# A change to a kernel

A Trainium2 kernel in Tile for eight cores. Each change is traced through the code before it is run; then its result is given, and at the end why.

## The inputs

From the reference program:

~~~python
D_MODEL = 2048
BATCH = 1
SEQ = 256
DEPTH = 1
RET_HEADS = 8
RET_QK_DIM = 128
RET_V_DIM = 256
RET_CHUNK = 128
RET_ROPE_BASE = 10000.0
SWA_Q_HEADS = 32
SWA_KV_HEADS = 8
SWA_HEAD_DIM = 64
SWA_WINDOW = 128
SWA_BLOCK = 128
D_FF = 5632
NORM_EPS = 1e-6
NEG_INF = -1e30
RET_QK_W = RET_HEADS * RET_QK_DIM
RET_V_W = RET_HEADS * RET_V_DIM
SWA_Q_W = SWA_Q_HEADS * SWA_HEAD_DIM
SWA_KV_W = SWA_KV_HEADS * SWA_HEAD_DIM
IN_SIZES = [RET_QK_W, RET_QK_W, RET_V_W, RET_V_W, SWA_Q_W, SWA_KV_W, SWA_KV_W, D_MODEL, D_MODEL]
IN_WIDTH = sum(IN_SIZES)
IN_SPLITS = [int(v) for v in np.cumsum(IN_SIZES)[:-1]]
N_MOD = 9
kernel_name = 'hybrid_retention_swa_macaron_adaln'
_drawn_inputs = setup_float32
def setup_float32(seed: int = 0) -> dict:
    key = jax.random.key(0)
    ks = jax.random.split(key, 18)
    f32 = jnp.float32
    D = D_MODEL
    def nrm(k, shape, scale):
        return jax.random.normal(k, shape, f32) * scale
    return {
        'x': nrm(ks[0], (BATCH, SEQ, D), 1.0),
        'c': nrm(ks[1], (BATCH, D), 1.0),
        'w_ada': nrm(ks[2], (DEPTH, D, N_MOD * D), 0.5 * D ** -0.5),
        'b_ada': nrm(ks[3], (DEPTH, N_MOD * D), 0.01),
        'norm_ffn1': 1.0 + nrm(ks[4], (DEPTH, D), 0.02),
        'w_ffn1_gu': nrm(ks[5], (DEPTH, D, 2 * D_FF), D ** -0.5),
        'w_ffn1_down': nrm(ks[6], (DEPTH, D_FF, D), D_FF ** -0.5),
        'norm_mix': 1.0 + nrm(ks[7], (DEPTH, D), 0.02),
        'w_in': nrm(ks[8], (DEPTH, D, IN_WIDTH), D ** -0.5),
        'w_ret_branch': nrm(ks[9], (DEPTH, RET_V_W, D), RET_V_W ** -0.5),
        'w_swa_branch': nrm(ks[10], (DEPTH, SWA_Q_W, D), SWA_Q_W ** -0.5),
        'w_out': nrm(ks[11], (DEPTH, D, D), D ** -0.5),
        'sinks': nrm(ks[12], (DEPTH, SWA_Q_HEADS), 1.0),
        'norm_ffn2': 1.0 + nrm(ks[13], (DEPTH, D), 0.02),
        'w_ffn2_gu': nrm(ks[14], (DEPTH, D, 2 * D_FF), D ** -0.5),
        'w_ffn2_down': nrm(ks[15], (DEPTH, D_FF, D), D_FF ** -0.5),
        'norm_final': 1.0 + nrm(ks[16], (D,), 0.02),
    }
def setup_float32(seed=0):
    import zlib
    import numpy as np
    out = dict(_drawn_inputs(seed))
    spreads = {}
    factors = {'b_ada': 6.85,
     'norm_ffn1': 8.0,
     'norm_mix': 8.0,
     'sinks': 64.0,
     'norm_ffn2': 21.86,
     'norm_final': 8.57}
    for name, (base, spread) in spreads.items():
        noise = np.random.default_rng([zlib.crc32(name.encode()), seed]).standard_normal(out[name].shape)
        drawn = base * np.exp(spread * noise) if base else spread * noise
        out[name] = __import__('jax').numpy.asarray(drawn.astype(out[name].dtype))
    for name, factor in factors.items():
        out[name] = (out[name] * factor).astype(out[name].dtype)
    return out
def setup_inputs():
    return {k: jnp.asarray(v).astype(jnp.bfloat16) for k, v in setup_float32(0).items()}
~~~

## The kernel

This version passes the check below. Parts that the changes do not touch are left out, as marked.

~~~python
import ml_dtypes
import numpy as np
import concourse.bass as bass
import concourse.tile as tile
from concourse import mybir
BF = mybir.dt.bfloat16
F32 = mybir.dt.float32
ACTF = mybir.ActivationFunctionType
ALU = mybir.AluOpType
AX = mybir.AxisListType
GROUPS = [list(range(8))]
D = 2048
EPS = 1e-6
W_IN_OFF = dict(rq=0, rk=1024, rv=2048, rg=4096, sq=6144, sk=8192, sv=8704, lr=9216, ls=11264)
# ... lines 15 to 25 left out
def _tables():
# ... lines 27 to 31 left out
    rope = np.stack([cos, sin], 1).astype(np.float32)
# ... lines 33 to 45 left out
    mask = np.stack([prev, cur], 1).astype(ml_dtypes.bfloat16)
    return rope, dm, mask
def kernel(tc, ins, outs):
# ... lines 49 to 51 left out
    rope_d = nc.inline_tensor(rope_np, name="rope_tab")
    dm_d = nc.inline_tensor(dm_np, name="dm_tab")
    mask_d = nc.inline_tensor(mask_np, name="mask_tab")
    ident_d = nc.inline_tensor(np.eye(128).astype(ml_dtypes.bfloat16), name="ident_tab")
    bulk = []
    def load(dst, src):
        i = nc.sync.dma_start(out=dst, in_=src)
        n = 2
        for d in dst.shape:
            n *= d
        queued = 0
        for prev, size in reversed(bulk):
            if queued >= QUEUED_BYTES:
                tc.add_manual_dep(
                    i.ins, prev.ins.name,
                    mybir.DependencyInfo(mybir.DependencyClass.Sync, mybir.DependencyReason.DATA),
                    reason="pace")
                break
            queued += size
        bulk.append((i, n))
    from contextlib import ExitStack
    es = ExitStack()
    with es:
        wp = es.enter_context(tc.sbuf_pool(name="wp", bufs=1))
        cp = es.enter_context(tc.sbuf_pool(name="cp", bufs=1))
        tp = es.enter_context(tc.sbuf_pool(name="tp", bufs=1))
        accp = es.enter_context(tc.psum_pool(name="accp", bufs=6))
        mp = es.enter_context(tc.psum_pool(name="mp", bufs=2))
        es.enter_context(tc.manual_schedule(engines={mybir.EngineType.PE, mybir.EngineType.SP, mybir.EngineType.DVE, mybir.EngineType.Activation}))
        def acc(dt=F32, n=512):
            return accp.tile([128, n], dt, tag="acc", name="acc")
        def misc(dt=F32, n=512):
# ... lines 84 to 89 stand in the diff
        nc.scalar.dma_start(out=cst[:], in_=ins["c"][0, :].rearrange("(k p) -> k p", p=128))
# ... lines 91 to 96 stand in the diff
        nc.gpsimd.memset(eps_f[:], EPS * D / 128)
        xc = cp.tile([128, 2, 256], BF, tag="qhl0", name="xc")
        nc.sync.dma_start(out=xc[:], in_=ins["x"][0, :, bass.ds(pid * 256, 256)].rearrange("(h p) f -> p h f", p=128))
        def load_ada(j, tag, k0=0, k1=16):
            if j not in ada_t:
                ada_t[j] = wp.tile([128, 16, 256], BF, tag=tag, name=f"ada{j}")
            for k in range(k0, k1, 4):
                n = 4
                load(ada_t[j][:, k:k + n, :],
                     ins["w_ada"][0, 128 * k:128 * (k + n), bass.ds(pid * 256 + 2048 * j, 256)]
                     .rearrange("(k p) f -> p k f", p=128))
        ada_t = {}
        load_ada(1, "C1", 0, 8)
        stackb = cp.tile([10, 256], BF, tag="khh", name="stackb")
        nc.sync.dma_start(out=stackb[0:9, :], in_=ins["b_ada"][0, :].rearrange("(j f) -> j f", j=9)[:, bass.ds(pid * 256, 256)])
        nc.sync.dma_start(out=stackb[9:10, :], in_=ins["norm_ffn1"][0:1, bass.ds(pid * 256, 256)])
        load_ada(1, "C1", 8, 16)
        load_ada(0, "C0")
        stack = cp.tile([48, 128], BF, name="stack")
        for i, nm in enumerate(["norm_mix", "norm_ffn2", "norm_final"]):
            src = ins[nm]
            src = src[:] if len(src.shape) == 1 else src[0, :]
            nc.scalar.dma_start(out=stack[16 * i:16 * i + 16, :], in_=src.rearrange("(k p) -> k p", p=128))
        def load_gu(w, tag, cs=range(4), tags=None):
            ts = []
# ... lines 122 to 133 stand in the diff
        def dn_cols(ts):
            return lambda k, ct: ts[ct // 4][:, k, (ct % 4) * 128:(ct % 4 + 1) * 128]
        def pad_dn(ts):
            for t in ts:
                nc.vector.memset(t[64:128, 5, :], 0.0)
        def load_dn(w, tags, name):
            ts = []
            for c in range(4):
                t = wp.tile([128, 6, 512], BF, tag=tags[c], name=f"{name}{c}")
                for k0, k1 in ((0, 3), (3, 5)):
                    load(t[:, k0:k1, :], w[0, k0 * 128:k1 * 128, c * 512:(c + 1) * 512]
                         .rearrange("(k p) f -> p k f", p=128))
                load(t[0:64, 5, :], w[0, 640:704, c * 512:(c + 1) * 512])
                ts.append(t)
            return ts
        gu1 = load_gu(ins["w_ffn1_gu"], "A", range(0, 1))
        def rsqrt(v, n, p=128, fill=()):
            I32 = mybir.dt.int32
            t = tp.tile([128, 16], I32, tag="nti", name="nti")
            y = tp.tile([128, 16], F32, tag="ny", bufs=2, name="ny")
            a = tp.tile([128, 16], F32, tag="na", name="na")
            t, y, a = t[0:p, 0:n], y[0:p, 0:n], a[0:p, 0:n]
            fill = list(fill)
            def other():
                if fill:
                    fill.pop(0)()
            nc.vector.tensor_scalar(t, v.bitcast(I32), 1, None, ALU.logical_shift_right)
            other()
            nc.vector.tensor_scalar(y.bitcast(I32), t, -1.0, float(0x5F376908), ALU.mult, ALU.add)
            for k in (1.5008789, 1.5000006):
                other()
                nc.vector.tensor_tensor(a, y, y, ALU.mult)
                other()
                nc.vector.scalar_tensor_tensor(a, a, -0.5, v, ALU.mult, ALU.mult)
                other()
                nc.vector.scalar_tensor_tensor(y, a, k, y, ALU.add, ALU.mult)
            while fill:
                other()
            return y
        mod_own = cp.tile([128, 9, 2], F32, name="mod_own")
        b_own = cp.tile([128, 10, 2], F32, name="b_own")
        def warm_pe(n):
# ... lines 176 to 182 stand in the diff
                    mm(ps[:, 2 * c:2 * c + 2], ada_t[j][:, kt, c * 128:(c + 1) * 128],
# ... lines 184 to 191 stand in the diff
            nc.vector.tensor_copy(src[:], mod_own[:, j0:j0 + n, :].rearrange("p j c -> p (j c)"))
            cc.remote_dma_broadcast_einops(mod_dst[j0][:], src[:], remote_sem=sem, repeat="R p f -> S p R f")
        def modx_recv(cc, sem, j0, n):
            dst = mod_dst[j0]
            cc.wait_inc(sem, 16, acquire=[dst[:]])
# ... lines 197 to 203 stand in the diff
            return t
        def flat(t):
            return t[:]
        first_in_bank = {}
        def nosync(a, b):
            tc.add_manual_dep(a.ins, b.ins.name,
# ... lines 210 to 216 stand in the diff
                for t in range(11):
                    st = kt == 0 and t % 4 == 0
                    i = mm(banks[t // 4][:, (t % 4) * 128:(t % 4 + 1) * 128], gu_lhsT(t, ts[c], kk), rhs(kt),
                           start=st, stop=(kt == 15), skip_group_check=True)
                    if kt == 0:
                        if st:
                            first_in_bank[t // 4] = i
                        else:
                            nosync(i, first_in_bank[t // 4])
                if kk in hooks:
                    hooks[kk]()
        def gu_evac(banks):
            th = tp.tile([128, 768], F32, tag="big4a", name="th")
            nc.scalar.activation(th[:, 0:512], banks[0][:], ACTF.Tanh, scale=0.5)
            nc.scalar.activation(th[0:128, 512:640], banks[1][:, 0:128], ACTF.Tanh, scale=0.5)
            nc.scalar.activation(th[0:64, 640:768], banks[1][0:64, 128:256], ACTF.Tanh, scale=0.5)
            s = tp.tile([128, 768], F32, tag="big4b", name="s")
            act = tp.tile([128, 6, 128], BF, tag="act", bufs=2, name="act")
            nc.vector.memset(act[64:128, 5, :], 0.0)
            af = act[:].rearrange("p k t -> p (k t)")
            nc.vector.scalar_tensor_tensor(s[:, 0:512], th[:, 0:512], 1.0, banks[0][:], ALU.add, ALU.mult)
            nc.vector.scalar_tensor_tensor(s[:, 512:640], th[:, 512:640], 1.0, banks[1][:, 0:128], ALU.add, ALU.mult)
            nc.vector.scalar_tensor_tensor(s[0:64, 640:768], th[0:64, 640:768], 1.0, banks[1][0:64, 128:256],
                                           ALU.add, ALU.mult)
            nc.vector.tensor_mul(af[:, 0:256], s[:, 0:256], banks[1][:, 256:512])
            nc.vector.tensor_mul(af[:, 256:640], s[:, 256:640], banks[2][:, 0:384])
            nc.vector.tensor_mul(af[0:64, 640:768], s[0:64, 640:768], banks[1][64:128, 128:256])
            return act
        def partial(cc, sems, dst, wfn, rhs, nk, hooks={}):
            src = tp.tile([128, 8, 16, 16], BF, tag="rsrc", bufs=2, name="rsrc")
            for b in range(4):
                bank = acc()
                for i in range(4):
                    ct = 4 * b + i
                    for k in range(nk):
                        mm(bank[:, i * 128:(i + 1) * 128], wfn(k, ct), rhs(k), start=(k == 0), stop=(k == nk - 1))
                iv = bank[:].rearrange("p (c s t) -> p c s t", c=4, s=8)
                ov = src[:, :, 4 * b:4 * b + 4, :].rearrange("p s c t -> p c s t")
                if b % 2:
                    nc.scalar.activation(ov, iv, ACTF.Copy)
                else:
                    nc.vector.tensor_copy(ov, iv)
                if b == 2:
                    scatter(cc, sems[0], src, dst, 0, 12)
                if b == 3:
                    scatter(cc, sems[1], src, dst, 12, 16)
                if b in hooks:
                    hooks[b]()
        def actf(act):
            return lambda k: act[:, k, :]
        def scatter(cc, sem, src, dst, c0, c1):
            d = dst[:, :, c0 * 16:c1 * 16]
            cc.remote_dma_broadcast_einops(d, src[:, :, c0:c1, :].rearrange("p s c t -> p s (c t)"), remote_sem=sem,
                                           rearrange="R p S f -> S p R f")
            cc.wait_inc(sem, 16, acquire=[d])
        def gather(cc, sem, src, dst):
            cc.remote_dma_broadcast_einops(dst[:], src, remote_sem=sem, repeat="R p f -> S p R f")
            cc.wait_inc(sem, 16, acquire=[dst[:]])
# ... lines 275 to 278 left out
        def reduce_residual(dst, gate, res, name, tag):
            ps = misc()
            for a, b in ((0, 192), (192, 256)):
                for r in range(8):
                    mm(ps[:, a:b], ident[:], dst[:, r, a:b], start=(r == 0), stop=(r == 7))
            t = tp.tile([128, 16, 16], F32, tag="t1k", bufs=4, name="rr")
            nc.vector.tensor_tensor(t[:], ps[:, 0:256].rearrange("p (c t) -> p c t", c=16), b_ct(gate), ALU.mult)
            x1 = cp.tile([128, 16, 16], F32, tag=tag, name=name)
            nc.vector.tensor_tensor(x1[:], t[:], res, ALU.add)
            return x1
        sums = {}
        def sq_sum(x1):
            sq = tp.tile([128, 16, 16], F32, tag="t1k", bufs=4, name="sq")
            nc.vector.tensor_tensor(sq[:], x1[:], x1[:], ALU.mult)
            ss = tp.tile([128, 16], F32, tag="ss", name="ss")
            nc.vector.tensor_reduce(ss[:], sq[:].rearrange("p c t -> p t c"), AX.X, ALU.add)
            sums[id(x1)] = ss
        def stat(x1, fill=()):
            ss = sums.pop(id(x1))
# ... lines 298 to 304 stand in the diff
            return u
        def modulated(u, rs, shift):
            h = tp.tile([128, 16, 16], BF, tag="hs", name="hs")
            nc.vector.tensor_tensor(u[:], u[:], b_t(rs), ALU.mult)
            nc.vector.tensor_tensor(h[:], u[:], b_ct(shift), ALU.add)
            return h
        rdst = [cp.tile([128, 8, 256], BF, name=f"rdst{h}") for h in range(2)]
        hdst = [cp.tile([128, 8, 256], BF, tag=f"hdst{h}", name=f"hdst{h}") for h in range(2)]
        def hk(h, kt):
            return hdst[h][:].rearrange("p r (c t) -> p r c t", c=16)[:, :, kt, :]
        sdst = cp.tile([128, 8, 2], F32, name="sdst")
        h0T = wp.tile([128, 2, 8, 256], BF, tag="B2", name="h0T")
        with tc.collective(replica_groups=GROUPS, shared_outs=[sdst[:], h0T[:]], sems=3) as cc:
            S = cc.sems
# ... lines 319 to 321 left out
            nc.vector.scalar_tensor_tensor(sqj[:, 1, :], xc[:, 1, :], 1.0, xc[:, 1, :], ALU.mult, ALU.mult,
                                           accum_out=xss[:, 1:2])
            gather(cc, S[0], xss[:], sdst)
            ps = misc(BF, 1024)
            nc.tensor.transpose(ps[:, 0:16], cst[:, :], ident[0:16, 0:16])
            cf = cp.tile([128, 16], F32, name="cf")
            nc.vector.tensor_copy(cf[:], ps[:, 0:16])
# ... lines 329 to 331 left out
            nc.vector.tensor_scalar(cs[:], cth[:], 0.5, 0.5, ALU.mult, ALU.add)
            nc.vector.tensor_tensor(cs[:], cs[:], cf[:], ALU.mult)
# ... lines 334 to 337 left out
            nc.vector.tensor_reduce(ssum[:], sdst[:].rearrange("p r h -> p h r"), AX.X, ALU.add)
            xms = cp.tile([128, 2], F32, name="xms")
            nc.vector.tensor_scalar(xms[:], ssum[:], 1.0 / D, EPS, ALU.mult, ALU.add)
            xrs = rsqrt(xms[:], 2)
            dg = [cp.tile([128, 2, 128], BF, tag=f"qk{h}", name=f"dg{h}") for h in range(2)]
            for h in range(2):
                nc.vector.tensor_scalar(dg[h][:, 0, :], ident[:], xrs[:, h:h + 1], None, ALU.mult)
                nc.vector.scalar_tensor_tensor(dg[h][:, 1, :], ident[:], xrs[:, h:h + 1], dg[h][:, 0, :],
                                               ALU.mult, ALU.subtract)
# ... lines 347 to 349 left out
            nc.vector.tensor_copy(b_own[:].rearrange("p j c -> p c j"),
                                  psb[:, 0:32].rearrange("p (c j) -> p c j", c=2)[:, :, 0:10])
            ada_mm(1)
            gs1 = cp.tile([128, 2], F32, name="gs1")
            nc.vector.scalar_tensor_tensor(gs1[:], mod_own[:, 1, :], 1.0, b_own[:, 9, :], ALU.add, ALU.mult)
            ada_mm(0)
# ... lines 356 to 361 left out
            for h in range(2):
                hs0 = cp.tile([128, 2, 128], BF, tag=f"sg{h}", name=f"hs0{h}")
                for c in range(2):
                    src = xnp[h][:, c * 128:(c + 1) * 128]
                    if h:
                        nc.scalar.activation(hs0[:, c, :], src, ACTF.Identity, bias=mod_own[:, 0, c:c + 1],
                                             scale=gs1[:, c:c + 1])
                    else:
                        nc.vector.tensor_scalar(hs0[:, c, :], src, gs1[:, c:c + 1], mod_own[:, 0, c:c + 1],
                                                ALU.mult, ALU.add)
                cc.remote_dma_broadcast_einops(h0T[:, h], hs0[:].rearrange("p c t -> p (c t)"),
                                               remote_sem=S[1 + h], repeat="R p f -> S p R f")
                cc.wait_inc(S[1 + h], 16, acquire=[h0T[:, h]])
        gu1 += load_gu(ins["w_ffn1_gu"], "A", range(1, 2))
        xs_in = tp.tile([32, D], BF, tag="big4b", name="xs_in")
        for h in range(2):
            nc.sync.dma_start(out=xs_in[16 * h:16 * h + 16, :],
                              in_=ins["x"][0, bass.ds(pid * 16 + 128 * h, 16), :])
        gu1 += load_gu(ins["w_ffn1_gu"], "A", range(2, 4))
        x1s = []
# ... lines 382 to 390 stand in the diff
            banks = [[acc() for _ in range(3)] for _ in range(2)]
            acts = []
            for c in range(4):
                for h in range(2):
# ... lines 395 to 400 stand in the diff
                    vecs = cp.tile([128, 48], F32, name="vecs")
                    nc.vector.tensor_copy(vecs[:], ps[:, 0:48])
                    g_mix, g_n2, g_fin = (vecs[:, 16 * i:16 * i + 16] for i in range(3))
                    ps = misc(BF, 1024)
                    for ct in range(16):
                        nc.tensor.transpose(ps[:, ct * 32:(ct + 1) * 32], xs_in[:, ct * 128:(ct + 1) * 128],
                                            ident[0:32, 0:32])
                    x_res = [cp.tile([128, 16, 16], F32, tag=f"xa{h}", name=f"x_res{h}") for h in range(2)]
                    for h in range(2):
                        nc.vector.tensor_copy(
# ... lines 411 to 426 stand in the diff
            for nm, off, w in (("rk", 128, 128), ("rq", 0, 128), ("sk", 1280, 64), ("sq", 1024, 256),
                               ("rv", 1344, 256), ("sv", 1600, 64), ("rg", 256, 256), ("lr", 512, 256),
                               ("ls", 768, 256)):
                for c in range(4):
# ... lines 431 to 454 stand in the diff
            vs = [cp.tile([128, 448], BF, name=f"v{h}") for h in range(2)]
            for h in range(2):
# ... lines 457 to 464 stand in the diff
            gather(cc, S[6], hh[:].rearrange("p c t -> p (c t)"), hdst[0])
            nsum1(1)
            sq_sum(x1s[1])
            u = scaled(x1s[1], gs2[:])
# ... lines 469 to 474 stand in the diff
                for q in range(4):
                    load(t[:, 4 * q:4 * q + 4, :],
                         ins[nm][0, 512 * q:512 * q + 512, :].rearrange("(k p) f -> p k f", p=128))
                wb.append(t)
            wo = wp.tile([128, 2, D], BF, tag="C2", name="wo")
            for k in range(2):
                for q in range(2):
                    load(wo[:, k, 1024 * q:1024 * q + 1024],
                         ins["w_out"][0, k * 128:(k + 1) * 128, 1024 * q:1024 * q + 1024])
            load_ada(5, "E0")
            load_ada(6, "E1")
            load_ada(7, "B1")
# ... lines 487 to 490 left out
            def proj(bank, slot, h, lhs):
                for kt in range(16):
                    mm(bank[:, slot * 128:(slot + 1) * 128], lhs(win[kt // 4], kt % 4), hk(h, kt),
                       start=(kt == 0), stop=(kt == 15))
            def mix_qk(h):
                b = acc()
                proj(b, 0, h, lambda w, k: w[:, k, 0:128])
                proj(b, 1, h, lambda w, k: w[:, k, 128:256])
                ta = tp.tile([128, 2, 128], F32, tag="t1k", bufs=4, name="ra")
                tb = tp.tile([128, 2, 128], F32, tag="t1k", bufs=4, name="rb")
                bv = b[:, 0:256].rearrange("p (a t) -> p a t", a=2)
                def tab(i, lo, hi):
                    return rope[lo:hi, i, h * 128:(h + 1) * 128].unsqueeze(1).to_broadcast([hi - lo, 2, 128])
                return [
                    lambda: nc.vector.tensor_tensor(tb[0:64], bv[64:128], tab(1, 64, 128), ALU.mult),
                    lambda: nc.vector.tensor_tensor(tb[64:128], bv[0:64], tab(1, 0, 64), ALU.mult),
                    lambda: nc.vector.tensor_tensor(ta[:], bv, tab(0, 0, 128), ALU.mult),
                    lambda: nc.vector.tensor_tensor(qk[h][:], ta[:], tb[:], ALU.add),
                ]
            def mix_s(h):
                bk = acc()
                proj(bk, 0, h, lambda w, k: w[:, k, 1280:1408])
                ks_ = slice(h * 128, (h + 1) * 128)
                nc.vector.tensor_copy(khh[0:64, ks_], bk[0:64, 0:128])
                nc.vector.tensor_tensor(kl0[0:64, ks_], bk[0:64, 0:128], khh[0:64, ks_], ALU.subtract)
                nc.scalar.activation(khh[64:128, ks_], bk[0:64, 0:128], ACTF.Copy)
                b = acc()
                proj(b, 0, h, lambda w, k: w[:, k, 1024:1152])
                proj(b, 1, h, lambda w, k: w[:, k, 1152:1280])
                bq = b[:, 0:256].rearrange("p (a t) -> p a t", a=2)
                qv = qhl[h][:].rearrange("p (c o) t -> p c o t", o=2)
                for o in range(2):
                    nc.scalar.activation(qv[0:64, :, o, :], bq[64 * o:64 * o + 64], ACTF.Copy)
                for o in range(2):
                    nc.vector.tensor_tensor(qv[64:128, :, o, :], bq[64 * o:64 * o + 64], qv[0:64, :, o, :], ALU.subtract)
            def mix_hc(h):
                hc = tp.tile([128, 16, 128], BF, tag="big4b", name="hc")
                dve = []
                for q in range(4):
                    o = hc[:, 4 * q:4 * q + 4, :].rearrange("p c (r t) -> p c r t", r=8)
                    i = hdst[h][:].rearrange("p r (c t) -> p c r t", c=16)[:, 4 * q:4 * q + 4]
                    if q % 2:
                        dve.append(lambda o=o, i=i: nc.vector.tensor_copy(o, i))
# ... lines 534 to 537 left out
            def mix_v(h):
                b = acc()
                hc = st["hc", h]
                for kt in range(16):
                    mm(b[:, 0:320], hc[:, kt, :], win[kt // 4][:, kt % 4, 1344:1664], start=(kt == 0), stop=(kt == 15))
                nc.scalar.activation(vs[h][:, 0:256], b[:, 0:256], ACTF.Copy)
                nc.vector.tensor_copy(vs[h][:, 320:384], b[:, 256:320])
            def mix_g(h):
                b = acc()
                proj(b, 0, h, lambda w, k: w[:, k, 256:384])
                proj(b, 1, h, lambda w, k: w[:, k, 384:512])
                thg = tp.tile([128, 2, 128], F32, tag="t1k", bufs=4, name="thg")
                bv = b[:, 0:256].rearrange("p (a t) -> p a t", a=2)
                nc.scalar.activation(thg[:], bv, ACTF.Tanh, scale=0.5)
                nc.vector.scalar_tensor_tensor(sg[h][:], thg[:], 1.0, bv, ALU.add, ALU.mult)
            def mix_l(h, mid=None):
                b = acc()
                for i in range(4):
                    proj(b, i, h, lambda w, k, i=i: w[:, k, 512 + 128 * i:640 + 128 * i])
                    if i == 1 and mid is not None:
                        mid()
                nc.scalar.activation(thl[h][:], b[:].rearrange("p (a t) -> p a t", a=4), ACTF.Tanh, scale=0.5)
            def ret_scores(h):
# ... lines 561 to 567 left out
                nc.vector.tensor_tensor(sT[:, lo:2, :], b[:, lo * 128:256].rearrange("p (a t) -> p a t", t=128),
                                        dm[:, lo:2, :], ALU.mult)
# ... lines 570 to 581 left out
            def ret_rms(h, fill=()):
                b, rss = st["ro", h]
                ms = tp.tile([128, 1], F32, tag="rms", name="rms")
                nc.vector.tensor_scalar(ms[:], rss[:], 4.0 / 256, 4.0 * EPS, ALU.mult, ALU.add)
                rs = rsqrt(ms[:], 1, fill=fill)
                ron = tp.tile([128, 256], BF, tag="ron", name="ron")
                nc.vector.tensor_scalar(ron[:], b[:, 0:256], rs, None, ALU.mult)
                st["ron", h] = ron
            def ret_norm(h):
                ps = misc(BF, 1024)
                for e in range(2):
                    nc.tensor.transpose(ps[:, e * 128:(e + 1) * 128], st["ron", h][:, e * 128:(e + 1) * 128], ident[:])
                nc.vector.tensor_tensor(osrc[h][:, 0:2, :], ps[:, 0:256].rearrange("p (a t) -> p a t", a=2), sg[h][:],
                                        ALU.mult)
            def swa_logits(h):
                nk = h + 1
                mx = tp.tile([128, 4], F32, tag="mx", name="mx")
                mv = mask[:, 2 - nk:2, :].rearrange("p a k -> p (a k)")
                bs = []
                for c in range(2):
# ... lines 602 to 609 left out
                    bs.append(bv)
                nm = tp.tile([128, 4], F32, tag="nm", name="nm")
                nc.vector.scalar_tensor_tensor(nm[:], mx[:], -0.125, nsink[:], ALU.mult, ALU.min)
                e = tp.tile([128, 4, nk * 128], F32, tag="big4a", name="e")
                den = tp.tile([128, 4], F32, tag="den", name="den")
                for j in range(4):
                    nc.scalar.activation(e[:, j, :], bs[j // 2][:, j % 2, :], ACTF.Exp, bias=nm[:, j:j + 1],
                                         scale=0.125, accum_out=den[:, j:j + 1])
                es_ = tp.tile([128, 4], F32, tag="es", name="es")
                nc.vector.tensor_tensor(es_[:], sink[:], nm[:], ALU.add)
                nc.scalar.activation(es_[:], es_[:], ACTF.Exp)
                st["sm", h] = e, den, es_
            def swa_p(h):
                nk = h + 1
                e, den, es_ = st["sm", h]
                nc.vector.tensor_tensor(den[:], den[:], es_[:], ALU.add)
# ... lines 626 to 628 left out
                for j in range(4):
                    if j < 2:
                        nc.vector.tensor_scalar(p[:, j, :], e[:, j, :], rec[:, j:j + 1], None, ALU.mult)
# ... lines 632 to 662 left out
                nc.scalar.activation(osrc[h][:, 2:4, :], b[:, 0:256].rearrange("p (a t) -> p a t", a=2), ACTF.Copy)
            for f in mix_hc(0):
                f()
            nc.vector.tensor_copy(sink[:], sink_b[:])
            nc.vector.tensor_scalar(nsink[:], sink_b[:], -1.0, None, ALU.mult)
# ... lines 668 to 687 stand in the diff
            for s in range(2):
                b = acc()
                for c in range(2):
                    for kt in range(16):
                        mm(b[:, c * 128:(c + 1) * 128], wb[s][:, kt, c * 128:(c + 1) * 128],
                           odst[h][:, kt // 2, (2 * s + kt % 2) * 128:(2 * s + kt % 2 + 1) * 128],
                           start=(kt == 0), stop=(kt == 15))
                def gate(b=b, s=s):
# ... lines 696 to 702 stand in the diff
            nc.vector.tensor_tensor(m[:], t[:, 0:2, :], t[:, 2:4, :], ALU.add)
# ... lines 704 to 710 stand in the diff
            mix_v(1)
            ret_scores(1)
            swa_logits(1)
            swa_p(1)
            mix_g(1)
            ret_out(1)
            mix_l(0, lambda: swa_tr(1))
            ret_rms(1)
            swa_pv(1)
            ret_norm(1)
            gather(cc, S[1], osrc[1][:].rearrange("p a t -> p (a t)"), odst[1])
            mA = ybranch(0)
            ada_mm(5)
            S = S2
            gate2 = cp.tile([128, 16], F32, name="gate2")
# ... lines 726 to 771 stand in the diff
            x3s = []
            def nsum3(h):
                x3s.append(reduce_residual(rdst[h], gate3[:], x2s[h][:], f"x3_{h}", f"xb{h}"))
            def fin_pre(h):
                nsum3(h)
                x3 = x3s[h]
                u = tp.tile([128, 16, 16], BF, tag="hs", name="uf")
                nc.vector.tensor_tensor(u[:], x3[:], b_ct(g_fin), ALU.mult)
                sq_sum(x3)
                return u
            def fin_norm(h, u):
                ss = sums.pop(id(x3s[h]))
                tps = []
                for g in range(2):
                    ps = acc(BF, 1024)
                    for i in range(8):
                        nc.tensor.transpose(ps[0:16, i * 128:(i + 1) * 128], u[:, 8 * g + i, :], ident[:])
                    tps.append(ps)
# ... lines 790 to 793 left out
                return tps, rsqrt(pm[0:16, 0:1], 1, 16)
            def fin_out(h, y):
                tps, rs = y
                yt = tp.tile([16, D], BF, tag="big4a", name="yrow")
                nc.scalar.activation(yt[:, 0:1024], tps[0][0:16, :], ACTF.Copy, scale=rs)
                nc.vector.tensor_scalar(yt[:, 1024:2048], tps[1][0:16, :], rs, None, ALU.mult)
                cc.remote_dma_broadcast_einops(fdst[h][:], yt[:], remote_sem=S[4 + h], repeat="R p f -> S (R p) f")
                cc.wait_inc(S[4 + h], 16, acquire=[fdst[h][:]])
            partial(cc, S[0:2], rdst[0], dn_cols(dn2), actf(acts2[0]), 6)
            ys = {}
            partial(cc, S[2:4], rdst[1], dn_cols(dn2), actf(acts2[1]), 6, {2: lambda: ys.update({0: fin_pre(0)})})
            fin_out(0, fin_norm(0, ys[0]))
            warm_pe(16)
# ... lines 807 to 810 left out
~~~

## The check

Each version is built for the chip and then run in the instruction-level simulator with its race detector on. The run must end, and the outputs must be finite and agree with the reference within bounds. A version can fail by a data race, a semaphore race, a deadlock, NaN or inf, wrong values, a read of memory that it has not written, or a refusal by the build. The simulator fills memory that was never written with NaN and refuses most reads of bytes that still belong to an earlier tile. Tile gives a tile its slot at its first write; tiles of one tag take their slots in the order in which the code first writes them, while other ready work may be reordered; a deadlock over slots is found when the kernel is built. The race detector takes semaphore waits and drains, with what follows from them, as order. Queue order serves between TensorE's matmuls and transposes, except in the row-tile case below; on another engine it does not order a compute instruction's write after an earlier compute instruction's read, whatever the distance. It also counts as data races, when nothing orders them, two engines on one PSUM bank and 32-partition quadrant, reads included; two matmuls from different row tiles of one tiling mode into one bank and quadrant; and two Pool instructions in which different Q7 cores both read or both write the same 16 partitions, the cores being counted from each operand's start partition. A wait on an engine's compute instruction covers its earlier compute instructions. Most reads of SBUF or PSUM bytes last written under another tensor's name are refused, padding included.

## Change 1, to the kernel above

~~~diff
--- before.py
+++ after.py
@@ -84,6 +84,8 @@
             return mp.tile([128, n], dt, tag="m", name="m")
         mm = nc.tensor.matmul
         pid = nc.sync.partition_id()
+        rope = cp.tile([128, 2, 256], F32, name="rope")
+        mask = cp.tile([128, 2, 128], BF, name="mask")
         warm = cp.tile([128, 1], F32, name="warm")
         nc.vector.memset(warm[:], 0.0)
         cst = cp.tile([16, 128], BF, name="cst")
@@ -91,6 +93,8 @@
         ident = cp.tile([128, 128], BF, name="ident")
         nc.scalar.dma_start(out=ident[:], in_=ident_d[:, :])
         nc.scalar.activation(warm[:], warm[:], ACTF.Tanh)
+        nc.gpsimd.dma_start(out=rope[:], in_=rope_d[:, :, :])
+        nc.gpsimd.dma_start(out=mask[:], in_=mask_d[:, :, :])
         ones_f = cp.tile([128, 128], F32, name="ones_f")
         nc.gpsimd.memset(ones_f[:], 1.0 / D)
         eps_f = cp.tile([128, 16], F32, name="eps_f")
@@ -122,12 +126,10 @@
             for c in cs:
                 t = wp.tile([128, 4, 1408], BF, tag=tags[c] if tags else f"{tag}{c}", name=f"gu{tag}{c}")
                 r0 = 512 * c
-                load(t[:, :, 704:768], w[0, r0:r0 + 512, bass.ds(pid * 704 + 5632 + 640, 64)]
-                     .rearrange("(k p) f -> p k f", p=128))
                 for kk in range(0, 4, 2):
-                    for off, src, n in ((0, 0, 704), (768, 5632, 640)):
-                        load(t[:, kk:kk + 2, off:off + n],
-                             w[0, r0 + kk * 128:r0 + kk * 128 + 256, bass.ds(pid * 704 + src, n)]
+                    for g in range(2):
+                        load(t[:, kk:kk + 2, 704 * g:704 * g + 704],
+                             w[0, r0 + kk * 128:r0 + kk * 128 + 256, bass.ds(pid * 704 + 5632 * g, 704)]
                              .rearrange("(k p) f -> p k f", p=128))
                 ts.append(t)
             return ts
@@ -176,7 +178,7 @@
             ps = misc()
             for _ in range(n):
                 mm(ps[:, 0:128], ident[:], ident[:], start=True, stop=True)
-        def ada_mm(j):
+        def ada_pe(j):
             ps = misc()
             for c in range(2):
                 for kt in range(16):
@@ -184,8 +186,13 @@
                        csil[:, kt, :], start=(kt == 0), stop=(kt == 15))
             t = tp.tile([128, 2], F32, tag="adt", name="adt")
             pv = ps[:, 0:4].rearrange("p (c two) -> p c two", c=2)
-            nc.vector.tensor_tensor(t[:], pv[:, :, 0], b_own[:, j, :], ALU.add)
-            nc.vector.tensor_tensor(mod_own[:, j, :], pv[:, :, 1], t[:], ALU.add)
+            return [
+                lambda: nc.vector.tensor_tensor(t[:], pv[:, :, 0], b_own[:, j, :], ALU.add),
+                lambda: nc.vector.tensor_tensor(mod_own[:, j, :], pv[:, :, 1], t[:], ALU.add),
+            ]
+        def ada_mm(j):
+            for f in ada_pe(j):
+                f()
         mods = cp.tile([128, 16, 9], F32, name="mods")
         def modx_send(cc, sem, j0, n):
             src = cp.tile([128, 2 * n], F32, name=f"msrc{j0}")
@@ -197,7 +204,7 @@
             for j in range(n):
                 nc.vector.tensor_copy(mods[:, :, j0 + j].rearrange("p (r c) -> p r c", c=2),
                                       dst[:, :, 2 * j:2 * j + 2])
-        mod_dst = {j0: cp.tile([128, 8, 2 * n], F32, name=f"mdst{j0}") for j0, n in ((2, 1), (3, 2), (5, 3), (8, 1))}
+        mod_dst = {j0: cp.tile([128, 8, 2 * n], F32, name=f"mdst{j0}") for j0, n in ((2, 1), (3, 2), (5, 1), (6, 2), (8, 1))}
         def gsmul(gain, j, name):
             t = cp.tile([128, 16], F32, name=name)
             nc.vector.scalar_tensor_tensor(t[:], mods[:, :, j], 1.0, gain, ALU.add, ALU.mult)
@@ -210,7 +217,10 @@
                               mybir.DependencyInfo(mybir.DependencyClass.NoSync, mybir.DependencyReason.DATA),
                               reason="bank order")
         def gu_lhsT(t, tile_, kk):
-            return tile_[:, kk, t * 128:(t + 1) * 128]
+            if t == 5:
+                return tile_[:, kk, :].rearrange("p (g f) -> p g f", g=2)[:, :, 640:704]
+            o = t * 128 if t < 5 else 704 + (t - 6) * 128
+            return tile_[:, kk, o:o + 128]
         def gu_part(banks, ts, c, rhs, hooks={}):
             for kk in range(4):
                 kt = 4 * c + kk
@@ -298,7 +308,7 @@
             ps = misc()
             mm(ps[:, 0:16], ones_f[:], eps_f[:], start=True, stop=False)
             mm(ps[:, 0:16], ones_f[:], ss[:], start=False, stop=True)
-            return rsqrt(ps[:, 0:16], 16, fill=fill)
+            return rsqrt(ps[:, 0:16], 16, fill=fill() if callable(fill) else fill)
         def scaled(x1, gs):
             u = tp.tile([128, 16, 16], F32, tag="u", name="u")
             nc.vector.tensor_tensor(u[:], x1[:], b_ct(gs), ALU.mult)
@@ -382,9 +392,9 @@
         with tc.collective(replica_groups=GROUPS,
                            shared_outs=[t[:] for t in (mod_dst[2], mod_dst[3], *rdst, *hdst)], sems=8) as cc:
             S = cc.sems
+            load_ada(2, "B0")
             dn1 = load_dn(ins["w_ffn1_down"], ("C0", "C1", "C2", "E0"), "dn1")
             pad_dn(dn1)
-            load_ada(2, "B0")
             load_ada(3, "B1")
             load_ada(4, "B3")
             warm_pe(26)
@@ -395,6 +405,9 @@
                     gu_part(banks[h], gu1, c, lambda kt, h=h: h0T[:, h, kt // 2, (kt % 2) * 128:(kt % 2 + 1) * 128])
                     if c == 3:
                         acts.append(gu_evac(banks[h]))
+                        if h == 0:
+                            ada_mm(2)
+                            modx_send(cc, S[0], 2, 1)
                 if c == 1:
                     ps = misc(BF, 1024)
                     nc.tensor.transpose(ps[:, 0:48], stack[:, :], ident[0:48, 0:48])
@@ -411,16 +424,11 @@
                             x_res[h][:], ps[:, 0:512].rearrange("p (c h t) -> p c h t", c=16, h=2)[:, :, h, :])
             gate1 = cp.tile([128, 16], F32, name="gate1")
             partial(cc, S[1:3], rdst[0], dn_cols(dn1), actf(acts[0]), 6)
-            ada_mm(2)
-            modx_send(cc, S[0], 2, 1)
-            ada_mm(3)
             win = []
             for c in range(4):
                 t = wp.tile([128, 4, 1664], BF, tag=f"A{c}", name=f"win{c}")
                 win.append(t)
-            rope = cp.tile([128, 2, 256], F32, name="rope")
             dm = cp.tile([128, 2, 128], F32, name="dm")
-            mask = cp.tile([128, 2, 128], BF, name="mask")
             sink_b = cp.tile([128, 4], BF, name="sink_b")
             sink = cp.tile([128, 4], F32, name="sink")
             nsink = cp.tile([128, 4], F32, name="nsink")
@@ -431,24 +439,18 @@
                     load(win[c][:, :, off:off + w],
                          ins["w_in"][0, c * 512:(c + 1) * 512, bass.ds(pid * w + W_IN_OFF[nm], w)]
                          .rearrange("(k p) f -> p k f", p=128))
-                if nm == "rq":
-                    nc.sync.dma_start(out=rope[:], in_=rope_d[:, :, :])
                 if nm == "sq":
-                    nc.sync.dma_start(out=mask[:], in_=mask_d[:, :, :])
                     nc.sync.dma_start(out=sink_b[:], in_=ins["sinks"][0:1, :].to_broadcast([128, 4]))
                     nc.sync.dma_start(out=dm[:], in_=dm_d[bass.ds(pid, 1), :, :, :].rearrange("o k a q -> (o k) a q"))
             def nsum1(h):
                 x1s.append(reduce_residual(rdst[h], gate1[:], x_res[h][:], f"x1_{h}", f"xb{h}"))
-            def after_b0():
+            def after_b1():
                 modx_recv(cc, S[0], 2, 1)
                 nc.vector.tensor_scalar(gate1[:], mods[:, :, 2], 0.25, None, ALU.mult)
+            def after_b2():
                 nsum1(0)
                 sq_sum(x1s[0])
-            rs1 = {}
-            def after_b1():
-                ada_mm(4)
-                modx_send(cc, S[3], 3, 2)
-                rs1[0] = stat(x1s[0])
+                ada_mm(3)
             khh = cp.tile([128, 256], BF, tag="khh", name="khh")
             kl0 = cp.tile([128, 256], BF, name="kl0")
             nc.vector.memset(kl0[64:128, :], 0.0)
@@ -457,8 +459,10 @@
                 nc.vector.memset(vs[h][:, 256:448], 0.0)
             qk = [cp.tile([128, 2, 128], BF, tag=f"qk{h}", name=f"qk{h}") for h in range(2)]
             qhl = [cp.tile([128, 4, 128], BF, tag=f"qhl{h}", name=f"qhl{h}") for h in range(2)]
-            partial(cc, S[4:6], rdst[1], dn_cols(dn1), actf(acts[1]), 6, {0: after_b0, 1: after_b1})
-            rs = rs1[0]
+            partial(cc, S[4:6], rdst[1], dn_cols(dn1), actf(acts[1]), 6, {1: after_b1, 2: after_b2})
+            idle = [lambda: None]
+            rs = stat(x1s[0], lambda: 2 * idle + ada_pe(4) + [lambda: modx_send(cc, S[3], 3, 2)])
+            warm_pe(30)
             modx_recv(cc, S[3], 3, 2)
             gs2 = gsmul(g_mix, 4, "gs2")
             hh = modulated(scaled(x1s[0], gs2[:]), rs, mods[:, :, 3])
@@ -469,6 +473,7 @@
             rs = stat(x1s[1])
             hh = modulated(u, rs, mods[:, :, 3])
             gather(cc, S[7], hh[:].rearrange("p c t -> p (c t)"), hdst[1])
+            warm_pe(16)
             wb = []
             for i, nm in enumerate(("w_ret_branch", "w_swa_branch")):
                 t = wp.tile([128, 16, 256], BF, tag=f"C{i}", name=f"wb{i}")
@@ -668,20 +673,21 @@
             for f in mix_qk(0):
                 f()
             mix_s(0)
+            for f in mix_qk(1):
+                f()
             mix_v(0)
             ret_scores(0)
             swa_logits(0)
             swa_p(0)
-            mix_g(0)
+            mix_s(1)
             ret_out(0)
             fill = mix_hc(1)
-            fill += mix_qk(1)
+            ret_rms(0, fill)
+            mix_g(0)
             swa_tr(0)
-            ret_rms(0, fill)
-            mix_s(1)
             swa_pv(0)
             ret_norm(0)
-        GT = ("B0", "B1", "B3", "B2")
+        GT = ("B0", "B3", "B2", "B1")
         gu2 = load_gu(ins["w_ffn2_gu"], "B", range(0, 1), GT)
         def ybranch(h, mid=None):
             t = tp.tile([128, 4, 128], F32, tag="big4a", name="yt")
@@ -696,7 +702,7 @@
                     nc.vector.scalar_tensor_tensor(t[:, 2 * s:2 * s + 2, :], thl[h][:, 2 * s:2 * s + 2, :], 1.0,
                                                    b[:, 0:256].rearrange("p (a t) -> p a t", a=2), ALU.add, ALU.mult)
                 if s == 0 and mid is not None:
-                    mid([gate])
+                    mid(gate)
                 else:
                     gate()
             m = tp.tile([128, 2, 128], BF, tag="mg", name="mg")
@@ -704,7 +710,8 @@
             return m
         odst = [wp.tile([128, 8, 512], BF, tag=f"B{3 - h}", name=f"odst{h}") for h in range(2)]
         with tc.collective(replica_groups=GROUPS,
-                           shared_outs=[t[:] for t in (*odst, mod_dst[5], mod_dst[8], *rdst, *hdst)], sems=10) as cc:
+                           shared_outs=[t[:] for t in (*odst, mod_dst[5], mod_dst[6], mod_dst[8], *rdst, *hdst)],
+                           sems=11) as cc:
             S2 = cc.sems
             S = S2[8:]
             gather(cc, S[0], osrc[0][:].rearrange("p a t -> p (a t)"), odst[0])
@@ -726,46 +733,52 @@
             x2s = []
             def wof(k, ct):
                 return wo[:, k, ct * 128:(ct + 1) * 128]
-            u2 = {}
             def nsum2(h):
                 x2s.append(reduce_residual(rdst[h], gate2[:], x1s[h][:], f"x2_{h}", f"xa{h}"))
                 sq_sum(x2s[h])
-                u2[h] = scaled(x2s[h], gs3[:])
             def norm2(h, fill=()):
                 rs = stat(x2s[h], fill)
-                hh = modulated(u2[h], rs, mods[:, :, 6])
+                hh = modulated(scaled(x2s[h], gs3[0][:]), rs, mods[:, :, 6])
                 gather(cc, S[6 + h], hh[:].rearrange("p c t -> p (c t)"), hdst[h])
+            gs3 = []
+            def mid_y(gate):
+                rs = stat(x2s[0], [gate])
+                ada_mm(6)
+                ada_mm(7)
+                modx_send(cc, S[10], 6, 2)
+                rs2.append(rs)
+            rs2 = []
+            def end_y():
+                modx_recv(cc, S[10], 6, 2)
+                gs3.append(gsmul(g_n2, 7, "gs3"))
+                hh = modulated(scaled(x2s[0], gs3[0][:]), rs2[0], mods[:, :, 6])
+                gather(cc, S[6], hh[:].rearrange("p c t -> p (c t)"), hdst[0])
+            modx_send(cc, S[4], 5, 1)
             partial(cc, S[0:2], rdst[0], wof, lambda k: mA[:, k, :], 2)
-            ada_mm(6)
-            ada_mm(7)
-            modx_send(cc, S[4], 5, 3)
             mix_l(1)
-            modx_recv(cc, S[4], 5, 3)
+            modx_recv(cc, S[4], 5, 1)
             nc.vector.tensor_scalar(gate2[:], mods[:, :, 5], 0.5, None, ALU.mult)
-            gs3 = gsmul(g_n2, 7, "gs3")
-            gu2 += load_gu(ins["w_ffn2_gu"], "B", range(1, 2), GT)
+            gu2 += load_gu(ins["w_ffn2_gu"], "B", range(1, 4), GT)
             load_ada(8, "E0")
             nsum2(0)
-            mB = ybranch(1, lambda fill: norm2(0, fill))
-            gu2 += load_gu(ins["w_ffn2_gu"], "B", range(2, 4), GT)
+            mB = ybranch(1, mid_y)
             partial(cc, S[2:4], rdst[1], wof, lambda k: mB[:, k, :], 2)
+            end_y()
             dn2 = load_dn(ins["w_ffn2_down"], ("A0", "A1", "A2", "A3"), "dn2")
             pad_dn(dn2)
             banks = [[acc() for _ in range(3)] for _ in range(2)]
             acts2 = {}
             gate3 = cp.tile([128, 16], F32, name="gate3")
-            def after_a1():
-                modx_recv(cc, S[5], 8, 1)
-                nc.vector.tensor_scalar(gate3[:], mods[:, :, 8], 0.25, None, ALU.mult)
-                nsum2(1)
-            gu_hooks = {(0, 1): {1: after_a1}, (0, 2): {0: lambda: norm2(1)}}
-            for h, c in ((0, 0), (0, 1), (0, 2), (1, 0), (1, 1), (1, 2), (0, 3), (1, 3)):
-                gu_part(banks[h], gu2, c, lambda kt, h=h: hk(h, kt), gu_hooks.get((h, c), {}))
-                if (h, c) == (0, 0):
-                    ada_mm(8)
-                    modx_send(cc, S[5], 8, 1)
-                if c == 3:
-                    acts2[h] = gu_evac(banks[h])
+            gu_hooks = {(0, 0): {3: lambda: nsum2(1)}, (0, 1): {3: lambda: norm2(1)}}
+            for h in range(2):
+                for c in range(4):
+                    gu_part(banks[h], gu2, c, lambda kt, h=h: hk(h, kt), gu_hooks.get((h, c), {}))
+                    if (h, c) == (1, 2):
+                        ada_mm(8)
+                        modx_send(cc, S[5], 8, 1)
+                acts2[h] = gu_evac(banks[h])
+            modx_recv(cc, S[5], 8, 1)
+            nc.vector.tensor_scalar(gate3[:], mods[:, :, 8], 0.25, None, ALU.mult)
         fdst = [cp.tile([128, D], BF, tag=f"hdst{h}", name=f"fdst{h}") for h in range(2)]
         with tc.collective(replica_groups=GROUPS, shared_outs=[t[:] for t in (*rdst, *fdst)], sems=6) as cc:
             S = cc.sems
~~~

### Trace

1. Hunks in order.
- `rope`, `mask`: tiles declared at the top, loaded on the gpsimd queue.
- `load_gu`: row is now gate 0:704, up 704:1408; `gu_lhsT` follows.
- `ada_mm` split into `ada_pe` plus closures; `mod_dst` keys become 2, 3, 5(n=1), 6(n=2), 8; `stat` accepts a callable fill.
- Collective 2: `load_ada(2)` before `dn1`, ada 2 inside the gu loop, hooks moved to b=1 and b=2, ada 4 as fill, two `warm_pe` calls.
- Mix order: `mix_qk(1)`, `mix_s(1)`, `mix_g(0)` moved.
- `GT` becomes B0, B3, B2, B1.
- Collective 3: `sems=11`, `mid_y`, `end_y`, all gu2 loads before `ybranch(1)`, plain h/c loops, late ada 8.

2. `rope` and `mask`. Both keep name, shape and dtype, and both are untagged, so no slot is shared. The DMAs do not cast, and DMA from GpSimd is legal. Their readers, `tab(...)` and `mv`, come much later and use the same tiles, so Tile orders them.

3. gu layout. g=0 writes columns 0:704 from `pid*704`; g=1 writes 704:1408 from `pid*704+5632`. With kk=0 and 2 all four planes are filled, so no column is left unwritten. Blocks: t=0 reads 0:128; t=4 reads 512:640; t=5 reads 640:704 of each half, giving [128, 2, 64]; t=6 reads 704:832; t=10 has o=704+512=1216, reading 1216:1344. The remaining 1344:1408 belongs to t=5. In `gu_evac`, block 5 is `banks[1][:, 128:256]`: partitions 0:64 are gate 640:704 and 64:128 are up 640:704. Block 6 is up 0:128 at `banks[1][:, 256:384]`. Every product pairs the same columns as before.

4. Is the two-run stationary operand legal? Partitions come from dim 0; the later dims step 704 and 1 inside the row, ending at 1408, so the access stays in the tensor. It has 128 columns for 128 output partitions. The Trainium skill describes an operand as a start address and step/count pairs, and 704 fits a 16-bit step. The moving side already uses [128, 8, 16] through `hk` with a flat output. Nothing printed refuses the form, yet it is a new shape for `lhsT`, so some risk remains.

5. `ada_pe(4)` as fill. `stat` takes misc slot A, runs its matmuls, then calls `fill()`, which takes slot B and issues 32 matmuls. The list is idle, idle, add, add, send. In `rsqrt`: after the shift idle; before y*y idle; before the next op the first add; before y's update the second add; second round, the send. So the send's copy of `mod_own[:, 3:5]` follows both adds, and ada 3 was done in `after_b2`. `v` stays in slot A until its last read in `rsqrt`; `warm_pe(30)` takes the slot that DVE releases first, here B after the second add, and DVE needs only matmuls already issued. Each DVE op has at most one PSUM input. The two misc slots suffice.

6. Collective 2 order. `ada_mm(2)` after h=0, c=3 needs ada2 in B0, a load placed ahead of `dn1`. The six acc banks are held, but it uses misc. `after_b1` receives S[0] and sets `gate1`; `after_b2` then runs `nsum1(0)`, which needs `rdst[0]` from S[1:3], sent before this partial on every core. Semaphores: S[0] modx, 1–2, 3 modx, 4–5, 6, 7: each used once within 8.

7. Mix order. `mix_qk(1)` before `mix_v(0)` only waits earlier for `hdst[1]`, whose gather precedes it. `mix_s(1)` writes `khh` columns 128:256 and `qhl[1]`; `swa_logits(0)` uses the first half. `mix_g(0)` writes `sg[0]` before `ret_norm(0)` reads it. `hc` (big4b) for h=1 waits for `mix_v(0)`, issued earlier. `swa_tr(0)` now follows the fill; the tag of `p` and the body of `swa_tr` are left out, so whether `p` shares a tag with `hc` is not settled here.

8. gu2 slots: the sharpest place. `GT` puts gu2[1] in B3 (`odst[0]`), gu2[2] in B2 (`odst[1]`), gu2[3] in B1 (ada7). All three are now loaded before `ybranch(1, mid_y)`, which still reads `odst[1]` and ada7. Overwrite? The slot is given only after release, which depends on all accessors of the old tile, so the SP loads wait. Cycle? SP at gu2[1] waits for `ybranch(0)`, earlier on PE. At gu2[2] it waits for the s=1 matmuls of `ybranch(1)`; at gu2[3] for `ada_mm(7)`. Those PE instructions need `odst[1]` (gathered earlier), `wb`, ada6 and ada7 (loaded earlier on SP), `rdst[0]` and `gate2` (received earlier). None needs gu2[2] or anything later on SP. Even if the S[10] send sat behind the loads, it is consumed only in `end_y`, after s=1. `ada8` in E0 waits for `ada_mm(5)` and is read in (1,2). No cycle forms.

9. `mid_y`/`end_y`. `mid(gate)` now passes a function, wrapped as `[gate]`. `rs2[0]` lives in tag "ny" (bufs=2) until `end_y`; no `rsqrt` runs in between. `ss` for x2[0] is popped before `nsum2(1)` writes the next. `gs3` is filled in `end_y` before `norm2(1)` reads `gs3[0]`. `mods` 6 and 7 are received before `gsmul` and the shift.

10. Semaphores of collective 3. `S2[8:]` uses 8 and 9; then 0–3 partials, 4 for ada 5, 5 for ada 8, 6 in `end_y`, 7 in `norm2(1)`, 10 for ada 6–7. `norm2(0)` is no longer called, so 6 has one use. `mod_dst[6]` is in `shared_outs`, and msrc5 and msrc6 are separate names.

11. Remote overwrite of `hdst`. A gather into `hdst[0]` needs x2[0], which needs every core's `rdst[0]` part, made from mA after `mix_l(0)`, the last reader of `hdst[0]`. For `hdst[1]`, `norm2(1)` needs every core's part from mB, hence after `mix_l(1)`. Both are ordered by data.

12. gu loop. (0,0) kk=3 runs `nsum2(1)`; (0,1) kk=3 runs `norm2(1)`; h=1 begins only after h=0, so `hk(1, ·)` follows that gather. `first_in_bank` is set anew at each kt=0. gate3 is written before collective 4 reads it.

13. Space: `mod_dst` 5 and 6 are 64+128 bytes against 192; the other growth is a small `msrc`.

14. Weighing. No certain fault was found. The riskiest new access is gu2[2] claiming B2 ahead of `odst[1]`'s readers, closed by release on all accessors and by `ybranch(1)` needing nothing later on SP. Behind it stand the two-run `lhsT` and the unseen tag of `p`. The forecast is a pass.

Verdict before the run: it passes the check (chance of passing: 77 in 100).

### Result

The version was refused by the build.

~~~text
AssertionError: matmul: the stationary operand (lhsT) lowers to [[5632, 128], [704, 2], [1, 64]], which must be a [K, M] pattern with exactly one free dimension (got 3 dims including the partition dim); slice or rearrange lhsT so its free dims merge (the compiler back end: "RHS AP can only have one free dimension")
~~~

## Trying a fix

The build refuses a stationary operand that keeps two free dimensions. In `[[5632, 128], [704, 2], [1, 64]]`, 5632 is 4 planes of 1408 columns, 704 the step between the halves, and 64 the run length. That is the `t == 5` branch of `gu_lhsT`, added by the change: gate 640:704 and up 640:704 no longer adjoin, so they cannot merge. Block 5 has to be one contiguous run. Restoring the old columns would undo the whole-row loads. Cutting the plain 704+704 row every 128 columns keeps them: block 5 becomes gate 640:704 over up 0:64, and blocks 6 to 10 start at up 64. Each up half-block then sits on the opposite 64 partitions from its gate, so `gu_evac` must multiply crosswise. Both weight sets share these helpers.

~~~diff
--- before.py
+++ after.py
@@ -218,8 +218,5 @@
                               reason="bank order")
         def gu_lhsT(t, tile_, kk):
-            if t == 5:
-                return tile_[:, kk, :].rearrange("p (g f) -> p g f", g=2)[:, :, 640:704]
-            o = t * 128 if t < 5 else 704 + (t - 6) * 128
-            return tile_[:, kk, o:o + 128]
+            return tile_[:, kk, t * 128:(t + 1) * 128]
         def gu_part(banks, ts, c, rhs, hooks={}):
             for kk in range(4):
@@ -249,7 +246,8 @@
             nc.vector.scalar_tensor_tensor(s[0:64, 640:768], th[0:64, 640:768], 1.0, banks[1][0:64, 128:256],
                                            ALU.add, ALU.mult)
-            nc.vector.tensor_mul(af[:, 0:256], s[:, 0:256], banks[1][:, 256:512])
-            nc.vector.tensor_mul(af[:, 256:640], s[:, 256:640], banks[2][:, 0:384])
-            nc.vector.tensor_mul(af[0:64, 640:768], s[0:64, 640:768], banks[1][64:128, 128:256])
+            nc.vector.tensor_mul(af[0:64, 0:384], s[0:64, 0:384], banks[1][64:128, 128:512])
+            nc.vector.tensor_mul(af[64:128, 0:256], s[64:128, 0:256], banks[1][0:64, 256:512])
+            nc.vector.tensor_mul(af[0:64, 384:768], s[0:64, 384:768], banks[2][64:128, 0:384])
+            nc.vector.tensor_mul(af[64:128, 256:640], s[64:128, 256:640], banks[2][0:64, 0:384])
             return act
         def partial(cc, sems, dst, wfn, rhs, nk, hooks={}):
~~~

Every `lhsT` is now 128 adjoining columns, and 11 blocks cover all 1408. The four products cover features 0:704 once; for instance block 10's upper half is up 640:704, meeting gate block 5. Each has one SBUF and one PSUM input, a crossing the kernel already used. No tile grows. The remaining risk is a second fault in the unseen bodies around the reordered mix, or in the moved weight loads, which the build had not yet reached. Chance of passing: 77 in 100.

The patched version passed the check.

The patch cures the fault for the check, though the version was not run on a chip. It keeps the whole-row loads and costs a fourth product per `gu_evac`. Three claims made before the run need correcting. "Block 5 has to be one contiguous run" is stricter than the message, which asks for exactly one free dim; one contiguous run is one way to meet it. "a crossing the kernel already used" holds for `s[0:64]` with `banks[1][64:128]`; no printed line used the reverse, `s[64:128]` with `banks[1][0:64]`. Nor were all moved loads unreached: `load_ada(2, "B0")` precedes the first `gu_part`.

## Why change 1 failed

The rule is one free dim for `lhsT`, and it comes from the message, which quotes the compiler back end. The two free dims here would merge only if the outer step equalled the inner step times the inner count; that is 704 against 1 times 64. Before the change `load_gu` put the last 64 up columns at `704:768`, right behind the gate tail, so `tile_[:, kk, t * 128:(t + 1) * 128]`, one run for every t, held gate 640:704 and up 640:704 together at `t == 5`.

On a chip. The build refuses this version, so no program exists and nothing reaches a chip.

The trace in hindsight. Step 4 reached the failing operand, noted that "some risk remains", and still let it through. It said "Nothing printed refuses the form", treating the absence of a rule as permission, and leaned on the moving side's [128, 8, 16] pattern, which shows nothing about the stationary side. It also counted 128 columns without asking whether the pattern merges into one run. The printed code gave a warning: other printed stationary operands, such as `ada_t[j][:, kt, c * 128:(c + 1) * 128]` and `ident[:]`, have one contiguous free run, and the old `load_gu` took care to place a 64-column up piece apart from the rest.

Step 14 then ranked the slot move of `GT` above this operand; the patched version passed with that move unchanged.

To carry over. When a relayout changes a matmul's `lhsT` slice, write its step/count pairs and check that the free dims merge into one; a multi-dim moving operand that passes says nothing about the stationary one.
